# A change to a kernel

A Trainium2 kernel in Tile. Each change is traced through the code before it is run; then its result is given, and at the end why.

## The inputs

From the reference program:

~~~python
D_MODEL = 2048
BATCH = 1
SEQ = 256
DEPTH = 1
CONV_WIDTH = D_MODEL // 2
DW_CONV_SIZE = 31
SG_WIDTH = D_MODEL // 2
SG_CHUNK = 128
SG_GROUPS = 8
SG_GROUP_DIM = SG_WIDTH // SG_GROUPS
N_HEADS = D_MODEL // 128
N_KV_GROUPS = 4
HEADS_PER_GROUP = N_HEADS // N_KV_GROUPS
HEAD_DIM = D_MODEL // 32
CMP_BLOCK = 32
CMP_STRIDE = 16
CMP_HIDDEN = 4 * HEAD_DIM
SLC_BLOCK = 64
SLC_TOP_N = 16
WINDOW = 512
NSA_Q_BLOCK = 64
D_FF = 5632
FFN_CONV_SIZE = 3
A_IN = 2 * CONV_WIDTH
B_IN = 2 * SG_WIDTH
Q_IN = N_HEADS * HEAD_DIM
KV_IN = 6 * N_KV_GROUPS * HEAD_DIM
NSA_GATE_IN = 3 * N_HEADS
MERGE_IN = 3 * D_MODEL
N_IN = A_IN + B_IN + Q_IN + KV_IN + NSA_GATE_IN + MERGE_IN
EPS = 1e-6
NEG = -1e30
FORCE = 1e4
kernel_name = "hybrid_conformer_gmlp_nsa_block"
~~~

The reference program's inputs, by name, type and shape:

~~~text
x: float32 [1, 256, 2048]
norm_mix_pre: float32 [1, 2048]
norm_mix_post: float32 [1, 2048]
norm_ffn_pre: float32 [1, 2048]
norm_ffn_post: float32 [1, 2048]
w_in: float32 [1, 2048, 12848]
conv_a_w: float32 [1, 31, 1024]
conv_a_b: float32 [1, 1024]
ln_a_g: float32 [1, 1024]
ln_a_b: float32 [1, 1024]
w_a_out: float32 [1, 1024, 2048]
ln_b_g: float32 [1, 1024]
ln_b_b: float32 [1, 1024]
sg_w: float32 [1, 8, 128, 128]
sg_b: float32 [1, 8, 128]
w_b_out: float32 [1, 1024, 2048]
cmp_pe_k: float32 [1, 32, 64]
cmp_w1_k: float32 [1, 32, 64, 256]
cmp_w2_k: float32 [1, 256, 64]
cmp_pe_v: float32 [1, 32, 64]
cmp_w1_v: float32 [1, 32, 64, 256]
cmp_w2_v: float32 [1, 256, 64]
w_c_out: float32 [1, 1024, 2048]
w_o: float32 [1, 2048, 2048]
w_up: float32 [1, 2048, 11264]
ffn_conv_w: float32 [1, 3, 11264]
ffn_conv_b: float32 [1, 11264]
w_down: float32 [1, 5632, 2048]
~~~

## The kernel

This version passes the check below. Parts that the changes do not touch are left out, as marked.

~~~python
from collections import deque
from contextlib import ExitStack
import concourse.bass as bass
import concourse.tile as tile
from concourse import mybir
from concourse._compat import with_exitstack
F32 = mybir.dt.float32
R = mybir.dt.float32r
AF = mybir.ActivationFunctionType
ALU = mybir.AluOpType
AX = mybir.AxisListType
PSUM = bass.MemoryType.PSUM
D = 2048
T = 256
KT = 16
FF = 5632
NFT = FF // 128
EPS = 1e-6
# ... lines 19 to 25 stand in the diff
TINY = 1e-30
NEG = -1e30
C_NMP, C_NFP, C_CW, C_CB, C_LG, C_LB, C_PK, C_PV, C_FW, C_FB = 0, 16, 32, 280, 288, 296, 304, 320, 336, 600
N_FP = 688
# ... lines 30 to 36 stand in the diff
    P0 = ctx.enter_context(tc.tile_pool(name="p0", bufs=1))
    PS = ctx.enter_context(tc.tile_pool(name="ps", bufs=4, space=PSUM))
    marks = set()
    PB = {}
    def banks(single, double):
        if PB:
            PB["ctx"].close()
        PB["ctx"] = ctx.enter_context(ExitStack())
        PB["pool"] = PB["ctx"].enter_context(tc.tile_pool(name=f"pb{single}{len(marks)}", bufs=single, space=PSUM))
        PB["double"] = double
    def bank(shape, name):
        return PB["pool"].tile(shape, F32, tag="bg", name=name)
    def two_banks(shape, name):
        return PB["pool"].tile(shape, F32, tag="bg2", bufs=PB["double"], name=name)
    def row(i0, n):
        return bass.AP(tensor=rows.tensor, offset=rows.offset + i0, ap=[[0, 128], [1, n]])
    bg = deque()
    debt = [0.0]
    def pump(ns):
        debt[0] = min(debt[0], 0.0) + ns if not bg else debt[0] + ns
        while bg and debt[0] > 0:
            try:
                debt[0] -= next(bg[0])
            except StopIteration:
                bg.popleft()
    uid = [0]
    behind = []
    def fetch(src, n):
        uid[0] += 1
        raw = P0.tile([128, 1024], F32, tag="wraw", bufs=5, name=f"wraw{uid[0]}")
        fetched[0] = nc.sync.dma_start(raw[:, :n], src).ins
        return raw
    fetched = [None]
    def split2(raw):
        hi = P0.tile([128, 1024], R, tag="whi", bufs=4, name="s" + raw.name)
        lo = P0.tile([128, 1024], R, tag="wlo", bufs=4, name="r" + raw.name)
# ... lines 73 to 79 left out
    def chained():
        order = ExitStack()
        for ins in chain:
            order.enter_context(tc.issue_after(ins))
        return order
    def piece(src, n, into=None):
        raw = fetch(src, n)
        if into:
            hl = into.pop(0)
            hi, lo = hl[:, 0], hl[:, 1]
        else:
            hi = P0.tile([128, 1024], R, tag="whi", bufs=4, name=f"whi{uid[0]}")
            lo = P0.tile([128, 1024], R, tag="wlo", bufs=4, name=f"wlo{uid[0]}")
        with ExitStack() as order:
            if behind:
                for ins in behind.pop(0):
                    order.enter_context(tc.issue_after(ins))
            else:
                order.enter_context(tc.high_priority(offset=int(PR)))
            S.activation(hi[:, :n], raw[:, :n], AF.Copy)
            V.tensor_sub(lo[:, :n], raw[:, :n], hi[:, :n].bitcast(F32))
        return hi, lo
# ... lines 102 to 105 left out
        ps = PS.tile([128, 2, T], F32, tag="acc", name=f"ps{uid[0]}")
# ... lines 107 to 109 left out
        for run in lumps(ps, ws, mov):
            run()
    def lumps(ps, ws, mov, t=None):
        ts = slice(0, T) if t is None else slice(t * 128, t * 128 + 128)
# ... lines 114 to 128 left out
    pe_last = [None]
    def in_line(work, *args):
        with tc.issue_after(pe_last[0]):
            pe_last[0] = work(*args)
    def mm_t(ps, xh, xl, hi, lo, first, last):
        PE.matmul(ps, lhsT=xh, rhs=hi, start=first, stop=False)
        PE.matmul(ps, lhsT=xh, rhs=lo, start=False, stop=False)
        return PE.matmul(ps, lhsT=xl, rhs=hi, start=False, stop=last).ins
    def until(name):
        while name not in marks:
            try:
                debt[0] -= next(bg[0])
            except StopIteration:
                bg.popleft()
# ... lines 143 to 146 left out
    def fsum(ps, dst, scale=1.0, rb=None):
        t1 = T1["pool"].tile([128, T], F32, tag="q", bufs=T1["bufs"], name=f"t1_{uid[0]}")
        with tc.high_priority(offset=int(PR)):
# ... lines 150 to 164 left out
        V.scalar_tensor_tensor(y, t, 1.5, y, op0=ALU.add, op1=ALU.mult)
# ... lines 166 to 170 left out
    P1 = P1c.enter_context(tc.tile_pool(name="p1", bufs=1))
    T1["pool"], T1["bufs"] = P1, 12
    def q1(name, shape=(128, T)):
        return P1.tile(list(shape), F32, tag="q", bufs=12, name=name)
    def s16(pool, shape, dt, name):
        return pool.tile(shape, dt, tag="s16", bufs=1 if pool is P0 else 3, name=name)
    def s8(shape, dt, name):
        return P1.tile(shape, dt, tag="s8", bufs=4, name=name)
# ... lines 179 to 198 left out
    ident = idn
# ... lines 200 to 202 left out
    wp0 = PS.tile([128, 512], F32, tag="acc", name="warm0")
    for i in range(int(NW0)):
        PE.matmul(wp0, lhsT=wz[:, 0:128], rhs=wz, start=True, stop=True)
# ... lines 206 to 210 left out
        return dg, V.tensor_scalar(dg, ident, r, None, op0=ALU.mult).ins
    def norm1(parts, nm, n=1):
        v = PZ.tile([128, n], F32, tag=f"ssv{n}", bufs=4, name="ssv" + nm)
        V.reduce_sum(v, parts, axis=AX.X)
# ... lines 215 to 217 left out
    junk = P0.tile([128, 512], mybir.dt.bfloat16, name="junk")
    hT = P0.tile([128, KT, 2, T], R, tag="hT", name="hT")
# ... lines 220 to 235 left out
    hb = hbr[:, 0:2304].rearrange("p (j c) -> p j c", j=8)
    rb = hbr[:, 2304:2560]
    rh = PZ.tile([128, 2], F32, name="rh")
# ... lines 239 to 263 left out
        with tc.high_priority(offset=int(PR)):
# ... lines 265 to 273 left out
        with tc.high_priority(offset=int(PR)):
# ... lines 275 to 279 left out
    pv = {(cb, t): PS.tile([128, 512], F32, tag="acc", name=f"pv{cb}_{t}") for cb in range(2) for t in range(2)}
    tss = [slice(t * 128, t * 128 + 128) for t in range(2)]
    for k in range(KT):
        for j, cb in ((k, 0), (k, 1)) if k < 14 else ((14, 0), (15, 0)) if k == 15 else ():
# ... lines 284 to 328 left out
        hi, lo = parts[j]
# ... lines 330 to 334 left out
        st = P1.tile([128, 2, 2, 6], F32, name="bst")
# ... lines 336 to 359 left out
        js = (2 * i, 2 * i + 1)
# ... lines 361 to 375 left out
        acc = q1("lnm")
# ... lines 377 to 382 left out
        acc = q1("lnv")
# ... lines 384 to 420 left out
        S.activation(tg, tg, AF.Tanh, scale=0.5)
# ... lines 422 to 550 left out
    pvs = [[PS.tile([128, 304 if b == 0 else 256], F32, tag="acc", name=f"pvs{t}{b}") for b in range(2)]
           for t in range(2)]
    for b, (w, each, a0) in enumerate(((304, 3, 0), (256, 4, KT * 304))):
        for k0 in range(0, KT, each):
# ... lines 555 to 568 left out
    V.tensor_scalar(gsgf, gsgf, 1.0, 0.5, op0=ALU.add, op1=ALU.mult)
# ... lines 570 to 574 left out
    Ct_box = {}
# ... lines 576 to 589 left out
        V.reduce_max(m, e, axis=AX.X)
# ... lines 591 to 595 left out
        V.reduce_sum(m, e, axis=AX.X)
        V.tensor_scalar(m, m, TINY, None, op0=ALU.max)
# ... lines 598 to 609 left out
    def in_turns(work):
        last = None
        for out, lhsT, rhs, start, stop in work:
            with ExitStack() as order:
                if last is not None:
                    order.enter_context(tc.issue_after(last))
                last = PE.matmul(out, lhsT=lhsT, rhs=rhs, start=start, stop=stop, skip_group_check=True).ins
    half = [slice(0, 64), slice(64, 128)]
    class Unit:
        def __init__(self, qt, gg, br):
            self.at = qt, gg, br
            self.nm = f"{qt}{gg}{br}"
# ... lines 622 to 641 left out
        def weights(self):
            qt, gg, br = self.at
            e, m, nk = self.e, self.m, (qt + 1) * 128
            for j in range(4):
                for r in range(2):
                    S.activation(e[r][:, j, 0:nk], e[r][:, j, 0:nk], AF.Exp, bias=m[:, r, j:j + 1],
                                 accum_out=m[:, r, 4 + j:5 + j])
            V.tensor_scalar(m[:, :, 4:8], m[:, :, 4:8], TINY, None, op0=ALU.max)
            V.reciprocal(m[:, :, 4:8], m[:, :, 4:8])
            c0 = 16 * (br + 1) + 8 * gg
            V.tensor_mul(m[:, :, 4:8], m[:, :, 4:8], gsg[:, qt, c0:c0 + 8].rearrange("p (r j) -> p r j", r=2))
            yield 500
            for j in range(4):
                for r in range(2):
                    S.activation(e[r][:, j, 0:nk], e[r][:, j, 0:nk], AF.Copy, scale=m[:, r, 4 + j:5 + j])
                    yield 30
        def values(self, O):
            qt, gg, br = self.at
            e, pt = self.e, self.pt
            for kb in range(qt + 1):
                pp = two_banks([128, 2, 4, 128], f"pp{self.nm}{kb}")
                for r in range(2):
                    for j in range(4):
                        PE.transpose(pp[:, r, j], e[r][:, j, kb * 128:kb * 128 + 128], ident)
                for r in range(2):
                    with ExitStack() as order:
                        if r:
                            order.enter_context(tc.issue_after(a))
                        a = S.activation(pt[r][:, kb], pp[:, r].rearrange("p j t -> p (j t)"), AF.Copy).ins
                yield 200
            if br == 0:
                for j in range(4):
                    PE.matmul(O[:, j], lhsT=vbd[:, gg, j], rhs=pct[qt][:, gg], start=(j == 0), stop=False,
                              skip_group_check=True)
            in_turns([(O[half[r]].rearrange("p j t -> p (j t)"),
                       vsw[:, kb, br * 256 + (2 * gg + r) * 64:br * 256 + (2 * gg + r) * 64 + 64], pt[r][:, kb],
                       False, (br, kb, r) == (1, 0, 0)) for kb in range(qt, -1, -1) for r in (1, 0)])
            yield 200
            if br == 0:
                return
            Ct = Ct_box["t"]
            ch = Ct[:, gg * 4:gg * 4 + 4, 0, qt * 128:qt * 128 + 128]
            cl = Ct[:, gg * 4:gg * 4 + 4, 1, qt * 128:qt * 128 + 128]
            S.activation(ch, O, AF.Copy)
            V.tensor_sub(cl, O, ch.bitcast(F32))
            yield 650
    def attn():
        units = [Unit(qt, gg, br) for qt in range(2) for gg in range(2) for br in range(2)]
        yield from units[0].scores()
        for n, u in enumerate(units):
            if n + 1 < len(units):
                yield from units[n + 1].scores()
            yield from u.weights()
# ... lines 695 to 700 stand in the diff
        Ct_box["t"] = s16(P1, [128, 8, 2, T], R, "Ct")
        Ct_box["ep"] = s16(P1, [128, 2, 2, 4, T], F32, "ep")
        banks(2, 1)
        yield 0
    def single():
        banks(4, 0)
        yield 0
    bg.append(alloc_C())
    bg.append(attn())
    bg.append(single())
    bg.append(mark("C"))
    BUDGET = BG
    mac = s16(P0, [128, 2, D], F32, "mac")
    mix = {}
    def branch(bi, act_of):
        for cb in range(4):
            pg = [PS.tile([128, 512], F32, tag="acc", name=f"pg{bi}{cb}{t}") for t in range(2)]
            for q in range(4):
                hs = granule(wt_g[(bi * 4 + cb) * 4 + q])
                for k in range(4 * q, 4 * q + 4):
                    hi, lo = hs[(k % 4) // 2]
                    c = slice((k % 2) * 512, (k % 2) * 512 + 512)
                    for t in range(2):
                        ts = slice(t * 128, t * 128 + 128)
                        mm_t(pg[t], hT[:, k, 0, ts], hT[:, k, 1, ts], hi[:, c], lo[:, c], k == 0, k == KT - 1)
                if q < 3:
                    pump(BUDGET)
            tgs = {}
            for t in range(2):
                for a in range(2):
                    tgs[t, a] = q1(f"mg{bi}{cb}{t}{a}")
                    with tc.high_priority(offset=int(PR)):
                        S.activation(tgs[t, a], pg[t][:, a * 256:a * 256 + 256], AF.Tanh, scale=rh[:, t:t + 1])
            marks.add("gates")
            pump(BUDGET)
            py = [PS.tile([128, 512], F32, tag="acc", name=f"py{bi}{cb}{t}") for t in range(2)]
            for q in range(2):
# ... lines 738 to 746 stand in the diff
                    c = slice((k % 2) * 512, (k % 2) * 512 + 512)
                    for t in range(2):
                        ts = slice(t * 128, t * 128 + 128)
                        mm_t(py[t], act[:, k, 0, ts], act[:, k, 1, ts], hi[:, c], lo[:, c], k == 0, k == 7)
                if q == 0:
                    pump(BUDGET)
            for t in range(2):
                for a in range(2):
                    cc = slice(cb * 512 + a * 256, cb * 512 + a * 256 + 256)
                    y = mac[:, t, cc] if bi == 0 else tgs[t, a]
                    with tc.high_priority(offset=int(PR)):
                        V.scalar_tensor_tensor(y, tgs[t, a], 1.0, py[t][:, a * 256:a * 256 + 256], op0=ALU.add,
# ... lines 759 to 780 stand in the diff
        G.dma_start(x2[:, t], x[t])
    rw = s8([128, D], F32, "rnmp")
    G.dma_start(rw, row(0, D))
    y1 = s16(P0, [128, 2, D], F32, "y1")
    ss1 = [PZ.tile([128, 4], F32, tag="ss4", bufs=3, name=f"ss1{t}") for t in range(2)]
# ... lines 786 to 792 stand in the diff
        ts = slice(t * 128, t * 128 + 128)
        for i in halves:
            k = 2 * p + i
            last = mm_t(po[cb, t], mh[:, k, ts], ml[:, k, ts], hl[0][:, i * 512:i * 512 + 512],
                        hl[1][:, i * 512:i * 512 + 512], k == 0, k == KT - 1)
        return last
    def done_o(cb, t):
        cc = slice(cb * 512, cb * 512 + 512)
        S.activation(junk, po[cb, t], AF.Square, accum_out=ss1[t][:, cb:cb + 1])
        if cb < 3:
            V.tensor_mul(y1[:, t, cc], po[cb, t], rw[:, cc])
            return
        assert t == 0
        with tc.high_priority():
            r1 = norm1(ss1[t], f"o{t}")
            V.tensor_mul(y1[:, t, cc], po[cb, t], rw[:, cc])
# ... lines 809 to 823 stand in the diff
        tr = PE.transpose(pt, y1[:, t, k * 128:k * 128 + 128], ident)
        w = fps[:, C_NFP + k:C_NFP + k + 1]
        if t == 0 and k < 14:
            order_of(order2)
        fixed(S, S.activation, h2[:, k, 0, ts], pt, AF.Copy, scale=w)
        fixed(V, V.scalar_tensor_tensor, h2[:, k, 1, ts], pt, w, h2[:, k, 0, ts].bitcast(F32), op0=ALU.mult,
              op1=ALU.subtract)
        order2[:] = seq[S] + seq[V]
# ... lines 832 to 848 stand in the diff
    ws2 = [[], []]
    for (cb, p), dst in zip(HELD, into):
        held.append(piece(wo(cb, p), 1024, None if dst is None else [dst]))
        mm_o(cb, 0, p, held[-1])
        if p == 7:
            if cb == 3:
                S.activation(warm, ss1[0][:, 2:3], AF.Sqrt)
            done_o(cb, 0)
    for n, (cb, p) in enumerate(HELD):
        for i in range(2):
            if n == 0 and i == 0:
                pe_last[0] = mm_o(cb, 1, p, held[n], (i,))
            else:
                in_line(mm_o, cb, 1, p, held[n], (i,))
            if (n, i) == (3, 1):
                h2 = P0.tile([128, KT, 2, T], R, tag="hT", name="h2T")
            k = 2 * n + i - 7
            if k == 14:
                order_of(order2)
                fixed(S, S.activation, junk, po[3, 1], AF.Square, accum_out=ss1[1][:, 3:4])
            for k in ([k] if 0 <= k < 14 else [14, 15] if k == 14 else []):
                in_line(enter2, 0, k)
                if k % 4 == 3:
                    up = wf_up[k // 8][:, k // 4 % 2 * 1024:k // 4 % 2 * 1024 + 1024]
                    if k < 15:
                        behind.append(tuple(order2))
                        ws2[k // 8].append(piece(up, 1024))
                    else:
                        raw = fetch(up, 1024)
        if p == 7 and cb == 2:
            done_o(cb, 1)
    pu2 = [PS.tile([128, 2, T], F32, tag="acc", name=f"pu{f}") for f in range(2)]
    def up_hi(f, ks, t):
        ts = slice(t * 128, t * 128 + 128)
        for k in ks:
            ins = PE.matmul(pu2[f][:, :, ts], lhsT=ws2[f][k // 8][0][:, k % 8 * 128:k % 8 * 128 + 128],
# ... lines 885 to 887 left out
    def up_lo(f, ks):
        for k in ks:
            ins = PE.matmul(pu2[f][:, 1], lhsT=ws2[f][k // 8][1][:, k % 8 * 128:k % 8 * 128 + 128],
                            rhs=h2[:, k, 0], start=False, stop=False, skip_group_check=True).ins
        return ins
    def residual(c):
        cc = slice(c * 512, c * 512 + 512)
# ... lines 895 to 898 left out
    fixed(V, V.reduce_sum, v1, ss1[1], axis=AX.X)
    fixed(V, V.tensor_scalar, v1, v1, 1.0 / D, EPS, op0=ALU.mult, op1=ALU.add)
    fixed(S, S.activation, r1, v1, AF.Sqrt)
    hi, lo = (P0.tile([128, 1024], R, tag=tag, bufs=4, name=tag + "last") for tag in ("whi", "wlo"))
# ... lines 903 to 907 left out
    fixed(V, V.scalar_tensor_tensor, r1, t1, 1.5, r1, op0=ALU.add, op1=ALU.mult)
# ... lines 909 to 937 left out
    P2b = P2b_ctx.enter_context(tc.tile_pool(name="p2b", bufs=1))
    T1["pool"], T1["bufs"] = P2b, 2
    rb2 = P2b.tile([128, T], F32, name="rb2")
    def small(name, shape=(128, T), dt=F32):
        return P2b.tile(list(shape), dt, tag="fa", bufs=5, name=name)
    ones2 = small("ones2", (128, 128))
    G.memset(ones2, 1.0)
    raw = [fetch(wf_up[2][:, a:a + 1024], 1024) for a in (0, 1024)]
    hs = []
    for i in range(2):
        hi, lo = (P0.tile([128, 1024], R, tag=tag, bufs=4, name=f"{tag}f2{i}") for tag in ("whi", "wlo"))
# ... lines 949 to 951 left out
    with ExitStack() as order:
        order.enter_context(tc.high_priority())
        for ins in seq[V] + seq[S]:
            order.enter_context(tc.issue_after(ins))
        junk3 = small("junk3", (128, 512), mybir.dt.bfloat16)
        for t in range(2):
            for c in range(4):
                xc = y1[:, t, c * 512:c * 512 + 512]
                if c % 2:
                    V.scalar_tensor_tensor(junk3, xc, 1.0, xc, op0=ALU.mult, op1=ALU.mult,
                                           accum_out=ss2[:, t, c:c + 1])
# ... lines 963 to 965 left out
    pu2.append(PS.tile([128, 2, T], F32, tag="acc", name="pu2"))
    for run in lumps(pu2[2], hs, h2):
# ... lines 968 to 979 left out
    def sums(st, a0, a1, k0, dst, do=loose):
# ... lines 981 to 989 left out
    for i in range(NFT):
        acc = []
        for v in range(2):
            f = 2 * i + v
            with tc.issue_after(pe_last[0]):
                pu = pu2[f] if f < 3 else ftile(wf_up[f], h2)
            s = P2b.tile([128, T], F32, tag="fs", bufs=2, name=f"fs{f}")
            fsum(pu, s, rb=rb2)
            a = small(f"fa{f}")
            w = [fps[:, C_FW + f * 3 + k:C_FW + f * 3 + k + 1] for k in range(3)]
            S.activation(a, s, AF.Identity, bias=fps[:, C_FB + f:C_FB + f + 1], scale=w[2])
            V.scalar_tensor_tensor(a[:, 1:T], s[:, 0:T - 1], w[1], a[:, 1:T], op0=ALU.mult, op1=ALU.add)
            V.scalar_tensor_tensor(a[:, 2:T], s[:, 0:T - 2], w[0], a[:, 2:T], op0=ALU.mult, op1=ALU.add)
            acc.append(a)
        S.activation(acc[0], acc[0], AF.Silu)
        V.tensor_mul(acc[0], acc[0], acc[1])
        ts = H1 if i in [k for k, _ in EARLY] else slice(0, T)
        h, l = g2(i, ts)
        S.activation(h, acc[0][:, ts], AF.Copy)
        V.tensor_sub(l, acc[0][:, ts], h.bitcast(F32))
        for j, (k0, k1) in enumerate(EARLY):
            if i == k0:
                first = acc[0]
            elif i == k1:
                st = P2b.tile([128, 4, 128], F32, tag="st", name=f"st{j}")
                sums(st, first, acc[0], k0, (se[:, 0, j], se[:, 1, j]))
    P2b_ctx.close()
    P2c = ctx.enter_context(tc.tile_pool(name="p2c", bufs=1))
    fin = P0.tile([128, 7168], F32, tag="hT", name="fin")
    res = fin[:, 0:4096].rearrange("p (t n) -> p t n", t=2)
    gain = fin[:, 4096:5120]
    sl = P2c.tile([128, 2, len(LATE), 3, 128], R, name="sl")
    turn = [0]
    def scratch():
        turn[0] ^= 1
        return fin[:, 5120 + 1024 * turn[0]:6144 + 1024 * turn[0]]
    PAIRS = EARLY + LATE
    ss3 = PZ.tile([128, 2, 8], F32, name="ss3")
# ... lines 1028 to 1045 stand in the diff
            main = [PS.tile([128, 512], F32, tag="acc", name=f"pd{p}a{i}") for i in range(4)]
            side = [bank([128, 512], f"pd{p}b{i}") for i in range(4)]
            if not p:
                main, side = side, main
            self.c = [main[0:2], main[2:4]]
            self.p1, self.p5, self.p6, self.p7 = side
            self.begun, self.left = set(), {}
        def mm(self, bank, a, w, last=False):
            first = id(bank) not in self.begun
            self.begun.add(id(bank))
            for j, (x, y) in enumerate(((0, 0), (0, 1), (1, 0))):
                ins = PE.matmul(bank, lhsT=a[x], rhs=w[y], start=first and j == 0, stop=last and j == 2).ins
            return ins
        def plain(self, i):
            hi, lo = weights(wt_dn[self.p, i])
            for n in range(2):
                c = slice(n * 512, n * 512 + 512)
                for t in range(2):
                    in_line(self.mm, self.c[t][n], g2(PLAIN[i], (H1, H2)[t]), (hi[:, c], lo[:, c]),
                            self.p == 0 and i == len(PLAIN) - 1)
        def quad(self, j):
            k0, k1 = PAIRS[j]
            last = j == len(PAIRS) - 1
            b, a = (fetch(wt_dq[self.p, j][:, x:x + 1024], 1024) for x in (0, 1024))
            L, U = slice(0, 512), slice(512, 1024)
            nm = f"q{self.p}_{j}"
            tt = scratch()
            (hb, lb), (ha, la), (ht, lt), (h4, l4) = (ring(nm + x) for x in "bat4")
            high(hb, b)
            fixed(V, V.tensor_sub, tt[:, L], b[:, L], a[:, U])
            fixed(V, V.tensor_sub, a[:, U], a[:, U], a[:, L])
            high(ha, a)
            rest(lb, b, hb)
            fixed(V, V.tensor_sub, tt[:, U], b[:, L], a[:, U])
            high(ht, tt)
            rest(la, a, ha)
            fixed(V, V.tensor_sub, b[:, U], b[:, U], tt[:, U])
            high(h4[:, L], b[:, U])
            rest(lt, tt, ht)
            rest(l4[:, L], b[:, U], h4[:, L])
            src, n = (se, j) if j < len(EARLY) else (sl, j - len(EARLY))
            s1, s2, s4 = ((src[:, 0, n, i], src[:, 1, n, i]) for i in range(3))
            for bank_, act, (h, l), c in (
                    (self.c[0][1], s4, (hb, lb), L), (self.c[0][0], g2(k1, H1), (hb, lb), U),
                    (self.p1, g2(k0, H1), (ha, la), L), (self.p5, s1, (ha, la), U),
                    (self.p7, g2(k0, H2), (ht, lt), L), (self.p6, s2, (ht, lt), U),
                    (self.c[1][0], g2(k1, H2), (h4, l4), L)):
                side = any(bank_ is x for x in (self.p1, self.p5, self.p6, self.p7))
                in_line(self.mm, bank_, act, (h[:, c], l[:, c]), last and side)
# ... lines 1095 to 1097 left out
        def combine(self):
            fixed(S, S.activation, self.at(0, 0), self.p1, AF.Copy)
            fixed(V, V.tensor_add, self.at(1, 0), self.p6, self.at(0, 0))
            fixed(V, V.tensor_add, self.at(0, 1), self.p5, self.at(1, 0))
            fixed(V, V.tensor_add, self.at(1, 1), self.p7, self.at(0, 1))
            fixed(V, V.tensor_add, self.at(1, 0), self.p7, self.at(1, 0))
        def result(self, t, n, do):
            r, col = self.at(t, n), 2 * self.p + n
            do(V, V.tensor_add, r, self.c[t][n], r)
            do(S, S.activation, junk, r, AF.Square, accum_out=ss3[:, t, col:col + 1])
        def result2(self, t, n):
# ... lines 1109 to 1113 left out
            V.scalar_tensor_tensor(junk[:, b], r[:, b], 1.0, r[:, b], op0=ALU.mult, op1=ALU.mult,
                                   accum_out=ss3[:, t, col + 1:col + 2])
        def weigh(self, t, n, do=loose):
            do(V, V.tensor_mul, self.at(t, n), self.at(t, n), gain[:, n * 512:n * 512 + 512])
    def late(j):
        k0, k1 = LATE[j]
# ... lines 1120 to 1125 left out
    first, second = Pair(0), None
# ... lines 1127 to 1140 left out
    for j in range(NQ):
# ... lines 1142 to 1153 left out
        for x in range(0 if j < NQ - 5 else 1 if j < NQ - 1 else KEEP - 4):
            k = NP - KEEP + len(kept)
            into = None
            if j < NQ - 1:
                kt = P2.tile([128, 11, T], R, tag=("gh", "gl")[j % 2], bufs=4, name=f"kept{k}")
                into = kt[:, 0:8].rearrange("p (a b) c -> p a (b c)", a=2)
# ... lines 1160 to 1162 left out
    for t in range(2):
# ... lines 1164 to 1178 left out
        for c in range(4):
            for x, w in ((c * 512, 512),) if c < 3 or t == 0 else ((1536, 256), (1792, 256)):
                cc = slice(x, x + w)
                V.scalar_tensor_tensor(res[:, t, cc], res[:, t, cc], r3, y1[:, t, cc], op0=ALU.mult, op1=ALU.add)
                nc.sync.dma_start(out[t, :, cc], res[:, t, cc])
def _layout(inp):
    import numpy as np
    c = np.ascontiguousarray
    f32 = np.float32
    g = {k: np.asarray(v) for k, v in inp.items()}
    w_in = g["w_in"][0]
    def feat(w, cols):
        k = w.shape[0] // 128
        w = w[:, cols].reshape(k, 128, -1, 128)
        return c(w.transpose(2, 1, 0, 3)).reshape(w.shape[2], 128, k * 128)
    def tok(w, cols):
        k = w.shape[0] // 512
        w = w[:, cols].reshape(k, 4, 128, -1, 512)
        return c(w.transpose(3, 0, 2, 1, 4)).reshape(w.shape[3] * k, 128, 2048)
    def pm(a, n):
        a = a.reshape(-1, n, 128)
        return a.transpose(2, 1, 0).reshape(128, -1)
    ar = np.arange
    a_cols = np.concatenate([np.concatenate([ar(128) + 128 * i, ar(128) + 1024 + 128 * i]) for i in range(8)])
    q_cols = np.concatenate([4096 + ar(64) + 64 * (4 * (2 * gg + r) + j)
                             for gg in range(2) for j in range(4) for r in range(2)])
    kv = 5120
    c_cols = np.concatenate([kv + ar(256), kv + 256 + ar(256), kv + 512 + ar(256), kv + 1024 + ar(256)])
    n_cols = 6656 + (ar(16)[None, :] * 3 + ar(3)[:, None]).reshape(-1)
    vs_cols = np.concatenate([kv + 768 + ar(256), n_cols, kv + 1280 + ar(256)])
    wt_vs = w_in[:, vs_cols].reshape(16, 128, 560).transpose(1, 0, 2)
# ... lines 1210 to 1219 stand in the diff
    w1 = np.stack([halves(g["cmp_w1_k"][0]), halves(g["cmp_w1_v"][0])])
    w1 = w1.reshape(2, 128, 4096)
    w2 = np.stack([g["cmp_w2_k"][0], g["cmp_w2_v"][0]]).reshape(2, 2, 128, 64)
    w2 = w2.transpose(2, 0, 1, 3)
    w2 = np.concatenate([w2, w2], axis=3)
    def paired(a):
        return a[..., up_cols]
    fp = np.concatenate([
        pm(g["norm_mix_pre"][0], 16), pm(g["norm_ffn_pre"][0], 16), pm(g["conv_a_w"][0], 8),
        pm(g["conv_a_b"][0], 8), pm(g["ln_a_g"][0], 8), pm(g["ln_a_b"][0], 8),
        halves(g["cmp_pe_k"][0]), halves(g["cmp_pe_v"][0]),
        pm(paired(g["ffn_conv_w"][0]), 2 * NFT), pm(paired(g["ffn_conv_b"][0]), 2 * NFT)], axis=1)
    rows = np.concatenate([g["norm_mix_post"][0], g["norm_ffn_post"][0], g["ln_b_g"][0], g["ln_b_b"][0],
                           g["sg_b"][0].reshape(-1)])
    dn = g["w_down"][0].reshape(NFT, 128, 2, 2, 512).transpose(2, 0, 3, 1, 4)
    plain = c(dn[:, PLAIN].transpose(0, 1, 3, 2, 4)).reshape(2, len(PLAIN), 128, 1024)
    k0, k1 = [k for k, _ in EARLY + LATE], [k for _, k in EARLY + LATE]
    quads = np.concatenate([dn[:, k1, 1], dn[:, k1, 0], dn[:, k0, 0], dn[:, k0, 1]], axis=3)
    cst = np.zeros((128, K_END), f32)
    p = ar(128)
    cst[:, K_ID:K_ID + 128] = np.eye(128)
    cst[:, K_MK + 128:K_MK + 256] = np.where(p[None, :] <= p[:, None], 0.0, NEG)
    n = ar(16)
    for qt in range(2):
        ok = (16 * n[None, :] + 31 <= qt * 128 + p[:, None]) & (n[None, :] < 15)
        cst[:, K_CA + 16 * qt:K_CA + 16 * qt + 16] = np.where(ok, 0.0, NEG)
        cst[:, K_C1 + 16 * qt:K_C1 + 16 * qt + 16] = ok
    pj, pr = p // 32, (p // 16) % 2
    cst[:, K_BM:K_BM + 128] = np.where(pr[:, None] == (p // 64)[None, :], 0.5, 0.0)
    cst[:, K_RJ:K_RJ + 4] = pj[:, None] == ar(4)[None, :]
    cst[:, K_KM:K_KM + 64] = np.where((p // 64)[:, None] == ((ar(64) // 16) % 2)[None, :], 0.5, 0.0)
    return {
        "x": c(g["x"].reshape(2, 128, D)), "xf": c(g["x"].reshape(T, KT, 128).transpose(2, 1, 0)), "fp": c(fp), "cst": cst, "rows": c(rows),
# ... lines 1253 to 1260 stand in the diff
    import concourse.bacc as bacc
    from concourse.bass_utils import run_bass_kernel_spmd
    lay = _layout(inputs)
    nc = bacc.Bacc("TRN2", target_bir_lowering=False, num_devices=1, dynamic_dma_scratch_size=2048)
    arrays, args = {}, []
    for name, a in lay.items():
        arrays[f"in_{name}_dram"] = a
        args.append(nc.dram_tensor(f"in_{name}_dram", a.shape, mybir.dt.from_np(a.dtype), kind="ExternalInput").ap())
    args.append(nc.dram_tensor("out_0_dram", (2, 128, D), F32, kind="ExternalOutput").ap())
    with tile.TileContext(nc, schedule_with_timeline_sim=True) as tc:
        block(tc, *args)
    r = run_bass_kernel_spmd(nc, [arrays], core_ids=[0])
    return np.asarray(r.results[0]["out_0_dram"]).reshape(1, T, D)
~~~

## The check

Each version is built for the chip and then run in the instruction-level simulator with its race detector on. The run must end, and the outputs must be finite and agree with the reference within bounds. A version can fail by a data race, a semaphore race, a deadlock, NaN or inf, wrong values, a read of memory that it has not written, or a refusal by the build. The simulator fills memory that was never written with NaN and refuses most reads of bytes that still belong to an earlier tile. Tile gives a tile its slot at its first write; tiles of one tag take their slots in the order in which the code first writes them, while other ready work may be reordered; a deadlock over slots is found when the kernel is built.

## Change 1, to the kernel above

~~~diff
--- before.py
+++ after.py
@@ -19,7 +19,12 @@
 EARLY = [(0, 1), (2, 3), (4, 5), (6, 7), (8, 9)]
 LATE = [(11, 12), (13, 14), (15, 16)]
 PLAIN = [*range(22, 33), 10, *range(17, 22), *range(33, NFT)]
-BA, BB, BC, BG = 2100, 2200, 2200, 2500
+BA, BB, BC, BG = 2100, 2200, 2200, 3000
+GQ = [(0, 1), (2, 3), (4, 5), (6, 7)]
+GP = [*range(8, 16)]
+WQ = [(0, 1), (2, 3)]
+WP = [*range(4, 16)]
+ORD = "PPqPqPqPqPPP", "PPPqPqPqPqPP", "PPPPPPqPPqPPPP"
 PR = 1000
 NW0, _ = 9, 6
 S1, S2, S3 = 6, 12, 14
@@ -30,7 +35,7 @@
 K_MK, K_CA, K_C1, K_BM, K_KM, K_RJ, K_ID, K_END = 0, 256, 288, 320, 448, 512, 516, 644
 @with_exitstack
 def block(ctx: ExitStack, tc: tile.TileContext, x, xf, fp, cst, rows, sgw, w1, w2, wf_a, wt_bv, wf_bu, wf_c,
-          wt_vs, wf_q, wt_g, wt_p, wt_o, wf_up, wt_dn, wt_dq, out):
+          wt_vs, wf_q, wt_g, wt_p, wt_o, wf_up, wt_dn, wt_dq, gc_k, gc_q, pc_k, o_k, o_q, out):
     nc = tc.nc
     V, S, PE, G = nc.vector, nc.scalar, nc.tensor, nc.gpsimd
     PZ = ctx.enter_context(tc.tile_pool(name="pz", bufs=1))
@@ -695,6 +700,21 @@
             if u.at[2] == 0:
                 O = bank([128, 4, 128], "O" + u.nm)
             yield from u.values(O)
+    sh = P1.tile([128, 2, len(GQ), 3, 128], R, name="sh")
+    def sums_gen():
+        for j, (k0, k1) in enumerate(GQ):
+            a = [q1(f"ga{j}{i}") for i in range(2)]
+            st = P1.tile([128, 3, 128], F32, tag="st", name=f"gst{j}")
+            for i, k in enumerate((k0, k1)):
+                V.tensor_add(a[i], hT[:, k, 0].bitcast(F32), hT[:, k, 1].bitcast(F32))
+            V.tensor_add(st[:, 0], a[0][:, 128:], a[1][:, 128:])
+            V.tensor_sub(st[:, 1], st[:, 0], a[0][:, 0:128])
+            V.tensor_sub(st[:, 2], a[1][:, 0:128], st[:, 1])
+            yield 1300
+            S.activation(sh[:, 0, j], st, AF.Copy)
+            V.tensor_sub(sh[:, 1, j], st, sh[:, 0, j].bitcast(F32))
+            yield 450
+    bg.append(sums_gen())
     for qt in range(2):
         bg.append(cmp_attn(qt))
     def alloc_C():
@@ -738,9 +758,6 @@
                 hs = granule(wt_p[(bi * 4 + cb) * 2 + q])
                 if cb == 0 and q == 0:
                     until("BAC"[bi])
-                    if bi == 2:
-                        mix["h"] = s16(P1, [128, KT, T], R, "mh")
-                        mix["l"] = s16(P1, [128, KT, T], R, "ml")
                 act = act_of()
                 for k in range(4 * q, 4 * q + 4):
                     hi, lo = hs[(k % 4) // 2]
@@ -759,22 +776,202 @@
                                                op1=ALU.mult)
                         if bi:
                             V.tensor_add(mac[:, t, cc], mac[:, t, cc], y)
-            if bi == 2:
-                bg.append(mix_gen(cb))
             pump(BUDGET)
-    def mix_gen(cb):
-        for k in range(4 * cb, 4 * cb + 4):
-            pt = bank([128, T], f"pm{k}")
-            for t in range(2):
-                PE.transpose(pt[:, t * 128:t * 128 + 128], mac[:, t, k * 128:k * 128 + 128], ident)
-            S.activation(mix["h"][:, k], pt, AF.Copy, scale=0.5)
-            V.scalar_tensor_tensor(mix["l"][:, k], pt, 0.5, mix["h"][:, k].bitcast(F32), op0=ALU.mult,
-                                   op1=ALU.subtract)
-            yield 500
+    seq = {}
+    def fixed(eng, op, *args, **kw):
+        with ExitStack() as order:
+            order.enter_context(tc.high_priority())
+            for ins in seq.get(eng, ()):
+                order.enter_context(tc.issue_after(ins))
+            seq[eng] = [op(*args, **kw).ins]
+    def order_of(last):
+        seq[V] = seq[S] = list(last)
+    def high(hi, x):
+        fixed(S, S.activation, hi, x, AF.Copy)
+    def rest(lo, x, hi):
+        fixed(V, V.tensor_sub, lo, x, hi.bitcast(F32))
+    def weights(src, into=None):
+        raw = fetch(src, 1024)
+        hi, lo = (into[:, 0], into[:, 1]) if into is not None else ring(raw.name)
+        high(hi, raw)
+        rest(lo, raw, hi)
+        return hi, lo
+    def ring(name):
+        return [P0.tile([128, 1024], R, tag=tag, bufs=4, name=f"{tag}{name}") for tag in ("whi", "wlo")]
     branch(0, lambda: Bt_box["t"])
     branch(1, lambda: At)
     until("A")
-    branch(2, lambda: Ct_box["t"])
+    until("C")
+    order_of(())
+    pe_last[0] = None
+    hooks, slot = [], [0]
+    def later(slots, *work):
+        hooks.extend((slot[0] + slots, w) for w in work)
+    def passed(n):
+        slot[0] += n
+        while hooks and hooks[0][0] <= slot[0]:
+            hooks.pop(0)[1]()
+    def lined(work, *args):
+        if pe_last[0] is None:
+            pe_last[0] = work(*args)
+        else:
+            in_line(work, *args)
+    tt_box = s8([128, 2, 1024], F32, "ttg")
+    rg = s8([128, 2, 2, 512], F32, "rg")
+    four = s8([128, 4, 512], R, "four")
+    class Seven:
+        def __init__(self, nm, act, main, side, k_src, q_src):
+            self.nm, self.act, self.side = nm, act, side
+            self.k_src, self.q_src = k_src, q_src
+            main = [main([128, 512], f"{nm}a{i}") for i in range(4)]
+            self.c = [main[0:2], main[2:4]]
+            self.p = None
+            self.begun = set()
+            self.nq = 0
+        def mm(self, bank_, a, w, last=False):
+            first = id(bank_) not in self.begun
+            self.begun.add(id(bank_))
+            for j, (x, y) in enumerate(((0, 0), (0, 1), (1, 0))):
+                ins = PE.matmul(bank_, lhsT=a[x], rhs=w[y], start=first and j == 0, stop=last and j == 2).ins
+            return ins
+        def plain(self, i, k, last):
+            hi, lo = weights(self.k_src[i])
+            for n in range(2):
+                c = slice(n * 512, n * 512 + 512)
+                for t in range(2):
+                    lined(self.mm, self.c[t][n], self.act(k, HH[t]), (hi[:, c], lo[:, c]), last)
+            passed(1)
+        def quad(self, j, k0, k1, sums, last):
+            if self.p is None:
+                self.p = [self.side([128, 512], f"{self.nm}b{i}") for i in range(4)]
+            p1, p5, p6, p7 = self.p
+            b, a = (fetch(self.q_src[j][:, x:x + 1024], 1024) for x in (0, 1024))
+            L, U = slice(0, 512), slice(512, 1024)
+            nm = f"{self.nm}q{j}"
+            self.nq += 1
+            tt = tt_box[:, self.nq % 2]
+            h4, l4 = four[:, self.nq % 2 * 2], four[:, self.nq % 2 * 2 + 1]
+            (hb, lb), (ha, la), (ht, lt) = (ring(nm + x) for x in "bat")
+            high(hb, b)
+            fixed(V, V.tensor_sub, tt[:, L], b[:, L], a[:, U])
+            fixed(V, V.tensor_sub, a[:, U], a[:, U], a[:, L])
+            high(ha, a)
+            rest(lb, b, hb)
+            fixed(V, V.tensor_sub, tt[:, U], b[:, L], a[:, U])
+            high(ht, tt)
+            rest(la, a, ha)
+            fixed(V, V.tensor_sub, b[:, U], b[:, U], tt[:, U])
+            high(h4, b[:, U])
+            rest(lt, tt, ht)
+            rest(l4, b[:, U], h4)
+            s1, s2, s4, s3 = sums
+            for bank_, act, (h, l), c in (
+                    (self.c[0][1], s4, (hb, lb), L), (self.c[0][0], self.act(k1, HH[0]), (hb, lb), U),
+                    (p1, self.act(k0, HH[0]), (ha, la), L), (p5, s1, (ha, la), U),
+                    (p7, s3, (ht, lt), L), (p6, s2, (ht, lt), U),
+                    (self.c[1][0], self.act(k1, HH[1]), (h4, l4), slice(0, 512))):
+                lined(self.mm, bank_, act, (h[:, c], l[:, c]), last and any(bank_ is x for x in self.p))
+            passed(3)
+        def combine(self):
+            p1, p5, p6, p7 = self.p
+            fixed(S, S.activation, rg[:, 0, 0], p1, AF.Copy)
+            fixed(V, V.tensor_add, rg[:, 1, 0], p6, rg[:, 0, 0])
+            fixed(V, V.tensor_add, rg[:, 0, 1], p5, rg[:, 1, 0])
+            fixed(V, V.tensor_add, rg[:, 1, 1], p7, rg[:, 0, 1])
+            fixed(V, V.tensor_add, rg[:, 1, 0], p7, rg[:, 1, 0])
+        def result(self, t, n):
+            fixed(V, V.tensor_add, rg[:, t, n], self.c[t][n], rg[:, t, n])
+        def run(self, order, ks, pairs=(), sums=None, between=None):
+            ks, pairs, ni, nj = list(ks), list(pairs), 0, 0
+            end = len(order) - len(order.rstrip("P"))
+            for x in order:
+                if x == "P":
+                    self.plain(ni, ks[ni], ni == len(ks) - 1)
+                    ni += 1
+                else:
+                    self.quad(nj, *pairs[nj], sums[nj], nj == len(pairs) - 1)
+                    nj += 1
+                    if nj == len(pairs):
+                        later(min(3, end), self.combine)
+                if between:
+                    between(ni + 2 * nj)
+            assert ni == len(ks) and nj == len(pairs)
+    HH = (slice(0, 128), slice(128, T))
+    def acc(shape, name):
+        return PS.tile(shape, F32, tag="acc", name=name)
+    def h_of(k, ts):
+        return hT[:, k, 0, ts], hT[:, k, 1, ts]
+    def c_of(k, ts):
+        return Ct_box["t"][:, k, 0, ts], Ct_box["t"][:, k, 1, ts]
+    def m_of(k, ts):
+        return mix["h"][:, k, ts], mix["l"][:, k, ts]
+    for j, (k0, k1) in enumerate(GQ):
+        a0, st = q1(f"s3a{j}"), q1(f"s3s{j}", (128, 128))
+        fixed(V, V.tensor_add, a0, hT[:, k0, 0].bitcast(F32), hT[:, k0, 1].bitcast(F32))
+        fixed(V, V.tensor_sub, st, a0[:, HH[0]], a0[:, HH[1]])
+        fixed(S, S.activation, hT[:, k0, 0, HH[1]], st, AF.Copy)
+        fixed(V, V.tensor_sub, hT[:, k0, 1, HH[1]], st, hT[:, k0, 0, HH[1]].bitcast(F32))
+    mix["h"] = s16(P1, [128, KT, T], R, "mh")
+    mix["l"] = s16(P1, [128, KT, T], R, "ml")
+    def gate(prod, t, n):
+        prod.result(t, n)
+        fixed(S, S.activation, rg[:, t, n], rg[:, t, n], AF.Tanh, scale=rh[:, t:t + 1])
+    def merge(prod, p, t, n):
+        cc = slice(p * 1024 + n * 512, p * 1024 + n * 512 + 512)
+        fixed(V, V.scalar_tensor_tensor, rg[:, t, n], rg[:, t, n], 1.0, prod.c[t][n], op0=ALU.add, op1=ALU.mult)
+        fixed(V, V.tensor_add, mac[:, t, cc], mac[:, t, cc], rg[:, t, n])
+    def turn(j, where):
+        pt = where([128, 2, T], f"pm{j}")
+        for i in range(2):
+            for t in range(2):
+                lined(lambda: PE.transpose(pt[:, i, t * 128:t * 128 + 128],
+                                           mac[:, t, (2 * j + i) * 128:(2 * j + i) * 128 + 128], ident).ins)
+        return pt
+    def settle(j, pt):
+        ks = slice(2 * j, 2 * j + 2)
+        fixed(S, S.activation, mix["h"][:, ks], pt, AF.Copy, scale=0.5)
+        fixed(V, V.scalar_tensor_tensor, mix["l"][:, ks], pt, 0.5, mix["h"][:, ks].bitcast(F32), op0=ALU.mult,
+              op1=ALU.subtract)
+    def turns(js, where, slots):
+        for j in js:
+            later(slots, lambda j=j, pt=turn(j, where): settle(j, pt))
+    def four_sums(j, k0, tail):
+        s3 = P1.tile([128, 2, 128], R, tag="q", bufs=12, name=f"ws3{j}")
+        a = tt_box[:, j % 2, 0:512].rearrange("p (k t) -> p k t", k=2)
+        st = tt_box[:, j % 2, 512:1024].rearrange("p (s t) -> p s t", s=4)
+        fixed(V, V.tensor_add, a, mix["h"][:, k0:k0 + 2].bitcast(F32), mix["l"][:, k0:k0 + 2].bitcast(F32))
+        fixed(V, V.tensor_add, st[:, 0], a[:, 0, HH[1]], a[:, 1, HH[1]])
+        fixed(V, V.tensor_sub, st[:, 1], st[:, 0], a[:, 0, HH[0]])
+        fixed(V, V.tensor_sub, st[:, 2], a[:, 1, HH[0]], st[:, 1])
+        fixed(S, S.activation, sh[:, 0, j], st[:, 0:3], AF.Copy)
+        fixed(V, V.tensor_sub, st[:, 3], a[:, 0, HH[0]], a[:, 0, HH[1]])
+        fixed(S, S.activation, s3[:, 0], st[:, 3], AF.Copy)
+        fixed(V, V.tensor_sub, sh[:, 1, j], st[:, 0:3], sh[:, 0, j].bitcast(F32))
+        fixed(V, V.tensor_sub, s3[:, 1], st[:, 3], s3[:, 0].bitcast(F32))
+        tail[j] = (s3[:, 0], s3[:, 1])
+    def three(j):
+        return [(sh[:, 0, j, i], sh[:, 1, j, i]) for i in range(3)]
+    g_sums = [three(j) + [h_of(k0, HH[1])] for j, (k0, _) in enumerate(GQ)]
+    for p in range(2):
+        gates = Seven(f"g{p}", h_of, bank, acc, gc_k[p], gc_q[p])
+        gates.run(ORD[p], GP, GQ, g_sums)
+        passed(0)
+        later(3, *[lambda t=t, n=n, a=gates: gate(a, t, n) for n in range(2) for t in range(2)])
+        outs = Seven(f"o{p}", c_of, acc, None, pc_k[p], None)
+        outs.run("P" * 8, range(8), between=(lambda i: turns((2 * i - 8, 2 * i - 7), bank, 3) if i in (4, 5) else None)
+              if p else None)
+        later(3, *[lambda t=t, n=n, a=outs, p=p: merge(a, p, t, n) for n in range(2) for t in range(2)])
+    W3 = {}
+    w_sums = {}
+    def w_between(i):
+        if i == 3:
+            turns((4, 5, 6, 7), acc, 1)
+        if i in (4, 5) and not i - 4 in w_sums:
+            four_sums(i - 4, WQ[i - 4][0], W3)
+            w_sums[i - 4] = three(i - 4) + [W3[i - 4]]
+    passed(0)
+    W = Seven("w", m_of, bank, acc, o_k, o_q)
+    W.run(ORD[2], WP, WQ, w_sums, w_between)
     mh, ml = mix["h"], mix["l"]
     x2 = s16(P1, [128, 2, D], F32, "x2")
     for t in range(2):
@@ -786,7 +983,7 @@
     ss2 = PZ.tile([128, 2, 4], F32, tag="ss8", name="ss2")
     po = {}
     def wo(cb, p):
-        return wt_o[cb * 4 + p // 2][:, (p % 2) * 1024:(p % 2) * 1024 + 1024]
+        return wt_o[cb * 4 - 8 + p // 2][:, (p % 2) * 1024:(p % 2) * 1024 + 1024]
     def mm_o(cb, t, p, hl, halves=(0, 1)):
         if p == 0 and 0 in halves:
             po[cb, t] = PS.tile([128, 512], F32, tag="acc", name=f"po{cb}_{t}")
@@ -809,15 +1006,6 @@
             for c in range(4):
                 cc = slice(c * 512, c * 512 + 512)
                 V.scalar_tensor_tensor(y1[:, t, cc], y1[:, t, cc], r1, x2[:, t, cc], op0=ALU.mult, op1=ALU.add)
-    seq = {}
-    def fixed(eng, op, *args, **kw):
-        with ExitStack() as order:
-            order.enter_context(tc.high_priority())
-            for ins in seq.get(eng, ()):
-                order.enter_context(tc.issue_after(ins))
-            seq[eng] = [op(*args, **kw).ins]
-    def order_of(last):
-        seq[V] = seq[S] = list(last)
     def enter2(t, k):
         pt = bank([128, 128], f"ptf{t}{k}")
         ts = slice(t * 128, t * 128 + 128)
@@ -832,17 +1020,19 @@
         return tr.ins
     order2 = []
     HELD = [(2, 5), (2, 6), (2, 7)] + [(3, p) for p in range(8)]
-    for cb in range(3):
-        for p in range(8):
-            if (cb, p) in HELD:
-                continue
-            hl = piece(wo(cb, p), 1024)
-            for t in range(2):
-                mm_o(cb, t, p, hl)
-            pump(1e6)
-        if cb < 2:
-            for t in range(2):
-                done_o(cb, t)
+    def first_o(t, n):
+        cc = slice(n * 512, n * 512 + 512)
+        W.result(t, n)
+        fixed(S, S.activation, junk, rg[:, t, n], AF.Square, accum_out=ss1[t][:, n:n + 1])
+        fixed(V, V.tensor_mul, y1[:, t, cc], rg[:, t, n], rw[:, cc])
+    for p in range(5):
+        hl = weights(wo(2, p))
+        for t in range(2):
+            in_line(mm_o, 2, t, p, hl)
+        if p == 2:
+            for n in range(2):
+                for t in range(2):
+                    first_o(t, n)
     h2k = P0.tile([128, 4, 2, 1024], R, tag="hT", name="h2k")
     into = [h2k[:, i] for i in range(4)] + [None] * 4 + [s8([128, 2, 1024], R, f"kept{i}") for i in range(3)]
     held = []
@@ -1028,18 +1218,6 @@
     G.memset(ss3, 0.0)
     nc.sync.dma_start(gain, row(2048, 1024))
     order_of(())
-    def high(hi, x):
-        fixed(S, S.activation, hi, x, AF.Copy)
-    def rest(lo, x, hi):
-        fixed(V, V.tensor_sub, lo, x, hi.bitcast(F32))
-    def weights(src, into=None):
-        raw = fetch(src, 1024)
-        hi, lo = (into[:, 0], into[:, 1]) if into is not None else ring(raw.name)
-        high(hi, raw)
-        rest(lo, raw, hi)
-        return hi, lo
-    def ring(name):
-        return [P0.tile([128, 1024], R, tag=tag, bufs=4, name=f"{tag}{name}") for tag in ("whi", "wlo")]
     class Pair:
         def __init__(self, p):
             self.p = p
@@ -1210,10 +1388,18 @@
     wt_vs = np.concatenate([wt_vs[:, :, 0:304].reshape(128, -1), wt_vs[:, :, 304:].reshape(128, -1)], axis=1)
     up_cols = np.concatenate([np.concatenate([ar(128) + 128 * i, FF + ar(128) + 128 * i]) for i in range(NFT)])
     c_rows = q_cols - 4096
-    wt_p = np.concatenate([tok(w, slice(None)) for w in
-                           (g["w_b_out"][0], g["w_a_out"][0], g["w_c_out"][0][c_rows])])
+    wt_p = np.concatenate([tok(w, slice(None)) for w in (g["w_b_out"][0], g["w_a_out"][0])])
     m0 = 6704
-    g_cols = np.concatenate([m0 + 2048 + ar(2048), m0 + ar(2048), m0 + 4096 + ar(2048)])
+    g_cols = np.concatenate([m0 + 2048 + ar(2048), m0 + ar(2048)])
+    def paired_cols(w, plain, pairs):
+        w = w.reshape(w.shape[0] // 128, 128, -1, 2, 512).transpose(2, 0, 3, 1, 4)
+        k0, k1 = [k for k, _ in pairs], [k for _, k in pairs]
+        one = c(w[:, plain].transpose(0, 1, 3, 2, 4)).reshape(w.shape[0], len(plain), 128, 1024)
+        two = np.concatenate([w[:, k1, 1], w[:, k1, 0], w[:, k0, 0], w[:, k0, 1]], axis=3) if pairs else None
+        return one, two
+    gc_k, gc_q = paired_cols(w_in[:, m0 + 4096:m0 + 6144], GP, GQ)
+    pc_k, _ = paired_cols(g["w_c_out"][0][c_rows], [*range(8)], [])
+    o_k, o_q = (a[0] for a in paired_cols(g["w_o"][0][:, 0:1024], WP, WQ))
     def halves(a):
         a = a.reshape(16, 2, 64, *a.shape[2:])
         return c(a.swapaxes(0, 1).swapaxes(1, 2)).reshape(128, 16, *a.shape[3:])
@@ -1253,8 +1439,8 @@
         "sgw": c(g["sg_w"][0].transpose(2, 0, 1)), "w1": w1, "w2": w2,
         "wf_a": feat(w_in, a_cols), "wt_bv": c(w_in[:, 3072:4096].reshape(KT, 128, 1024)), "wf_bu": feat(w_in, slice(2048, 3072)),
         "wf_c": feat(w_in, c_cols), "wt_vs": wt_vs, "wf_q": feat(w_in, q_cols), "wt_g": tok(w_in, g_cols),
-        "wt_p": wt_p, "wt_o": tok(g["w_o"][0], slice(None)), "wf_up": feat(g["w_up"][0], up_cols),
-        "wt_dn": plain, "wt_dq": quads,
+        "wt_p": wt_p, "wt_o": tok(g["w_o"][0], slice(1024, 2048)), "wf_up": feat(g["w_up"][0], up_cols),
+        "wt_dn": plain, "wt_dq": quads, "gc_k": gc_k, "gc_q": c(gc_q), "pc_k": pc_k, "o_k": c(o_k), "o_q": c(o_q),
     }
 def kernel(**inputs):
     import numpy as np
~~~

### Trace

1. The diff in order.
 - Constants: BG becomes 3000; GQ, GP, WQ, WP and ORD are new.
 - `block` takes `gc_k, gc_q, pc_k, o_k, o_q`.
 - `sh` (P1) and `sums_gen` (tags q, st) are new.
 - `branch` loses its `bi == 2` parts, and `mix_gen` goes.
 - `seq`, `fixed`, `high`, `rest`, `weights` and `ring` move up.
 - `Seven` is new, with s8 tiles `tt_box`, `rg`, `four` and PSUM tags acc and bg. Hooks, the in-place hT write, `gate`, `merge`, `turn`, `settle` and `four_sums` are also new.
 - `wo` is re-indexed; `first_o` replaces the cb 0 and 1 output columns.
 - `_layout` splits the weights.

2. Arguments and layout.
 - The dict ends `wt_dn, wt_dq, gc_k, gc_q, pc_k, o_k, o_q`, the signature's order.
 - `paired_cols` on 2048 gate columns gives (2,16,2,128,512). `gc_k` is therefore (2,8,128,1024) and `gc_q` (2,4,128,2048). `pc_k` is (2,8,128,1024). For `w_o[:, 0:1024]` the leading size is 1, and `a[0]` removes it.
 - `tok(w_o[:,1024:])` has 8 rows. `cb * 4 - 8 + p // 2` runs 0..3 for cb 2 and 4..7 for cb 3.
 - `wt_g` needs at most (4+3)*4+3 = 31 of 32; `wt_p` needs at most 15 of 16. All indices fit.

3. Algebra of one quad. Columns are [k1 n1, k1 n0, k0 n0, k0 n1], so bL=B22, bU=B21, aL=B11, aU=B12.
 - ttL = B22-B12; aU = B12-B11; ttU = B22-aU; bU = B21-ttU.
 - Sums: st0 = A21+A22, st1 = st0-A11, st2 = A12-st1, and S3 = A11-A21. Unpacking `s1, s2, s4, s3` matches `three(j) + [s3]`.
 - `combine`: r10 = p6+p1, r01 = p5+r10, r11 = p7+r01, then r10 += p7. With c[0][0]=A12·B21, c[0][1]=S4·B22 and c[1][0]=A22·bU, this is the seven-product form.
 - Are b and a overwritten too early? `rest(lb, b, hb)` comes before bU changes. aU changes after ttL has read it, before `high(ha, a)`, as needed. These V operations are chained.

4. hT in place. `hT[:, k0, 0, HH[1]]` receives S3 for k0 = 0, 2, 4, 6. Does anyone still need A21 afterwards? Branches 0 and 1 are emitted earlier. `sums_gen` sits in bg ahead of `mark("C")`, and `until("C")` drains it before this loop. Later gate reads use k0 HH[0], k1 both halves, S3, and plain k 8..15. None wants the old value. The old readers are tracked tile accesses, so the write waits for them.

5. Hook slots and PSUM, gates p=0. ORD[0] = "PPqPqPqPqPPP": 8 P, 4 q, end = 3. Main tiles take 4 bg banks; side tiles take 4 acc banks at the first quad, after branch 1's py readers. After the fourth quad `later(3, combine)` fires on the last P, so the acc banks have their readers emitted before outs0 writes its four acc tiles. `gate` fires after outs0's third P and releases bg before g1 writes.

6. Gates p=1. "PPPqPqPqPqPP" has end 2. `merge` for outs0 is due at +3, the third P, so acc is released and rg is free before the first quad allocates its side tiles. Combine fires at +2. Could combine overwrite an rg still holding tanh? Merge is emitted four quads earlier. That closes it.

7. Outs p=1 with transposes. At i=4 `turns((0,1))`, at i=5 `turns((2,3))`, into bg; the g1 gates ran at i=3, so their c banks have been read. Columns read are 0..1023, merged under p=0. Settles are due at slots +7 and +8, both within the 8 P. Targets stay monotone, so the front-only pop in `passed` does not strand one.

8. W. "PPPPPPqPPqPPPP" has 12 P and 2 q. The first four P use k=4..7, settled in step 7. At the third P outs1's merges fire. Then `turns((4,5,6,7), acc, 1)` reads columns 1024..2047 and takes four acc banks released by merge. Settle falls on the fourth P, before k=8 is used. At i=4 and 5 `four_sums` reads k 0..1 and 2..3, written by settles 0 and 1. Quad 0 comes at i=6, so `w_sums[0]` exists, and the four acc banks are free because settle has read pm4..7. Combine fires on the third of the last four P. No hook remains.

9. Accumulation flags. Each bank is one group: `start` only on the first matmul by `id`, objects kept alive in self.c and self.p. Main banks always begin with P. The Trainium skill's PSUM page says `first_mm` clears bits over the whole bank; pm tiles hold four transposes in one bank, but nothing accumulates there. Each gate, outs and W accumulator has its own 2 KiB bank. V operations take one PSUM input each, since combine first copies p1 to SBUF, satisfying the page's limit of one PSUM tensor input.

10. Slots.
 - s8 has 4 slots of 8 KiB: tt_box, rg, four, rw. `kept0..2` reuse three; their writes follow the last quad and `first_o`, in code order.
 - s16 in P1: mh and ml take two slots beside Ct; x2 comes after Ct's last matmul.
 - y1 takes mac's single P0 slot. Its first write, in `first_o`, follows the W transposes that finish reading mac.
 - whi/wlo: three pairs per quad out of four; h4 lives in `four`.
 - q: ws3 tiles hold two of 12. The ga tiles are short-lived.
 No waiting cycle appears, since these hand-overs and the PE, S and V chains follow emission order.

11. Names. `turn` is later rebound to a list and `acc` to a list in the FFN loop. All hooks and Seven calls have run by then. `scratch` wants the list. `order_of(())` resets seq; `enter2` resets it again through order2.

12. Output part. po[2,0] and po[2,1] take two acc banks after combine has read W.p, po[3,·] the other two. `first_o` fills ss1 columns 0 and 1 and y1 columns 0..1023; `done_o` fills cb 2 and 3. `warm` reads column 2, written by done_o(2,0).

13. Scaling. Branches 0 and 1 add (1+tanh)·py; `merge` adds the same, and settle scales by 0.5. tanh takes `rh[:, t]` as before.

14. Space. `sh` adds 2*4*3*128*4 = 12288 bytes and st 1536 in P1. Known P0 tags are about 101.5 KiB and P1 q, s16 and s8 are 92 KiB; the attention tiles stand in left-out lines, so the total cannot be formed. This stays open.

15. Weighing. The riskiest new access is the in-place S3 write to hT, closed by `until("C")` and tracked readers. PSUM hand-overs all have their readers emitted before the next writer. The only open point is SBUF room for about 13.5 KiB. The forecast is that it passes, with a build refusal for space as the main alternative.

Verdict before the run: it passes the check (chance of passing: 75 in 100).

### Result

The version passed the check.

## Why change 1 passed

A near version read memory that it had not written, or went out of bounds:

~~~text
RuntimeError: Attempt to read data for sbuf tensor mh_6034 (id: 877) accessed memory that's potentially conflicting with
  - ep_4592 (line 181, id: 695)
~~~

From that version to this one:

~~~diff
--- before.py
+++ after.py
@@ -23,7 +23,7 @@
 GQ = [(0, 1), (2, 3), (4, 5), (6, 7)]
 GP = [*range(8, 16)]
-WQ = [(0, 1), (2, 3), (4, 5)]
-WP = [*range(6, 16)]
-ORD = "PPqPqPqPqPPP", "PPPqPqPqPqPP", "PPPPPPqPqPqPP"
+WQ = [(0, 1), (2, 3)]
+WP = [*range(4, 16)]
+ORD = "PPqPqPqPqPPP", "PPPqPqPqPqPP", "PPPPPPqPPqPPPP"
 PR = 1000
 NW0, _ = 9, 6
@@ -967,8 +967,7 @@
         if i == 3:
             turns((4, 5, 6, 7), acc, 1)
-        if i == 4:
-            for j, (k0, _) in enumerate(WQ):
-                four_sums(j, k0, W3)
-                w_sums[j] = three(j) + [W3[j]]
+        if i in (4, 5) and not i - 4 in w_sums:
+            four_sums(i - 4, WQ[i - 4][0], W3)
+            w_sums[i - 4] = three(i - 4) + [W3[i - 4]]
     passed(0)
     W = Seven("w", m_of, bank, acc, o_k, o_q)
~~~

The easiest place to break was the third `P` of the W product. `turns((4, 5, 6, 7), acc, 1)` runs in `w_between` only at `i == 3`, after three plain steps have been issued. It settles k 8..15 one slot later, in the fourth step's `passed(1)`. Until then, only k 0..7 of `mh` and `ml` are written.

`WP = [*range(4, 16)]` gives the first four steps k 4, 5, 6, 7, all settled during the second outs product. The fifth step is the first to read k = 8, after its settle.

The near version had `WP = [*range(6, 16)]`, so its first three steps read k 6, 7, 8. The third read k = 8 before any instruction had written it. That part of `mh` still belonged to `ep`, allocated under the same `s16` tag, which matches the message naming `mh` and `ep`; the exact k is likely, not printed.

The rule comes from the message and the stated check: the simulator refuses most reads of bytes that still belong to an earlier tile. The per-pair `four_sums` calls at `i` 4 and 5 read k 0..3, also settled.

On a chip. No chip run of this version is shown, and a pass in the simulator leaves that open.

The trace in hindsight. Step 8 decided it: "The first four P use k=4..7, settled in step 7" and "Settle falls on the fourth P, before k=8 is used" are the closing facts, and both recount correctly. Step 15 nevertheless names the `hT` write as riskiest.

Step 12 is false in "`done_o` fills cb 2 and 3": `done_o` asserts `t == 0` for cb 3, and `ss1[1]` column 3 comes from `fixed(S, S.activation, junk, po[3, 1], AF.Square, accum_out=ss1[1][:, 3:4])`.

Step 14 rested on left-out lines; the pass settles that the added 13,824 bytes per partition fit.

To carry over. When a matmul schedule consumes slices that deferred hooks produce, list for each step the slice it reads and the slot in which that slice is written, including whether the hook is queued before or after the step. Repeat this when the order string or index list shifts.
